# A change to a kernel

A Trainium2 kernel in raw Bass. Each change is traced through the code before it is run; then its result is given, and at the end why.

## The inputs

From the reference program:

~~~python
D_MODEL = 1024
BATCH = 1
SEQ = 512
DEPTH = 1
DSA_PATTERNS = ((128, 1), (512, 4), (2048, 16))
DSA_GROUPS = 3
DSA_HEADS = 8
DSA_HEAD_DIM = 64
DSA_WIDTH = DSA_HEADS * DSA_HEAD_DIM
DSA_BLOCK = 128
ROPE_THETA = 10000.0
GDN_HEADS = 8
GDN_KEY_DIM = 64
GDN_VAL_DIM = 64
GDN_K_WIDTH = GDN_HEADS * GDN_KEY_DIM
GDN_V_WIDTH = GDN_HEADS * GDN_VAL_DIM
GDN_CONV = 4
GDN_CHUNK = 64
NORM_EPS = 1e-6
IN_SIZES = (
    DSA_GROUPS * 3 * DSA_WIDTH,
    DSA_WIDTH,
    2 * GDN_K_WIDTH + GDN_V_WIDTH,
    GDN_V_WIDTH,
    GDN_HEADS,
    GDN_HEADS,
    D_MODEL,
    D_MODEL,
)
IN_WIDTH = sum(IN_SIZES)
GRID_W = 64
CTX_LEN = 256
HEAD_DIM = D_MODEL // 16
A_HEADS = 4
B_HEADS = 4
C_HEADS = 8
A_WIDTH = A_HEADS * HEAD_DIM
B_WIDTH = B_HEADS * HEAD_DIM
C_WIDTH = C_HEADS * HEAD_DIM
MIX_WIDTH = A_WIDTH + B_WIDTH + C_WIDTH
HGRN_CHUNK = 16
HGRN_F_FLOOR = 1e-20
RWKV_W_RANK = 64
RWKV_A_RANK = 64
RWKV_G_RANK = 128
RWKV_LN_EPS = 64e-5
NA_WIN_ROWS = 8
NA_WIN_COLS = 16
def setup_inputs(seed=0):
    out = dict(first_inputs(seed))
    for name, value in second_inputs(seed + 1).items():
        if name != "x":
            out[name + "_2"] = value
    return out
def setup_inputs(seed=0):
    import zlib
    import numpy as np
    out = dict(_drawn_inputs(seed))
    spreads = {}
    factors = {'gdn_norm_w': 3.034,
     'ctx_2': 13.748,
     'norm1_gain_2': 8.0,
     'norm2_gain_2': 37.808,
     'b_ada_2': 2.973,
     'hgrn_gn_gain_2': 64.0,
     'rwkv_w_up_2': 30.384,
     'rwkv_a0_2': 8.0,
     'rwkv_kk_scale_2': 200.0,
     'rwkv_k_a_2': 8.0,
     'rwkv_ln_gain_2': 200.0,
     'rwkv_ln_bias_2': 200.0,
     'na_q_gain_2': 64.0,
     'na_k_gain_2': 64.0,
     'na_rpb_2': 200.0,
     'b_router_group_2': 64.0,
     'b_router_expert_2': 64.0,
     'c_ctx_2': 6.438,
     'rwkv_w0_2': 8.0}
    for name, (base, spread) in spreads.items():
        noise = np.random.default_rng([zlib.crc32(name.encode()), seed]).standard_normal(out[name].shape)
        drawn = base * np.exp(spread * noise) if base else spread * noise
        out[name] = jnp.asarray(drawn.astype(out[name].dtype))
    for name, factor in factors.items():
        out[name] = (out[name] * factor).astype(out[name].dtype)
    return out
~~~

## The kernel

This version passes the check below. Parts that the changes do not touch are left out, as marked.

~~~python
import math
from contextlib import ExitStack
import numpy as np
import concourse.bass as bass
from concourse import mybir
F32 = mybir.dt.float32
ALU = mybir.AluOpType
ACT = mybir.ActivationFunctionType
AX = mybir.AxisListType
P = 128
S = 512
CTX = 256
T2 = CTX + S
D = 1024
KD = D // P
TT = S // P
# ... lines 17 to 19 left out
N_EXP = 32
N_GRP = 4
EPG = N_EXP // N_GRP
D_EXP = 512
FT = D_EXP // P
# ... lines 25 to 29 left out
class Item:
    def __init__(self, segs, values):
        self.segs, self.values = segs, values
class Chain:
    def __init__(self, eng, sem):
        self.eng, self.sem, self.n = eng, sem, 0
# ... lines 36 to 39 left out
class Stage:
    FIRST, SET = 124, 62
    turn = 0
    def __init__(self, nc, name, *sems):
        self.nc, self.name, self.sems, self.ctx = nc, name, sems, ExitStack()
    def __enter__(self):
        nc, s = self.nc, Kept()
        assert len(self.sems) <= self.SET
# ... lines 48 to 64 left out
class Program:
    def __init__(self, sems, **engines):
        self.sems, self.engines = list(sems), engines
# ... lines 68 to 70 left out
    for share, prog in parts:
# ... lines 72 to 93 left out
    for share, prog in parts:
# ... lines 95 to 105 left out
class Stream:
    N = 3
    def __init__(self, nc, ring, tiles, wider):
        self.ring, self.tiles, self.at, self.extra = ring, tiles, 0, None
        self.slot = [g % (self.N + 1) if g < wider else (g - wider) % self.N for g in range(len(tiles))]
        self.before = [max((b for b in range(g) if self.slot[b] == self.slot[g]), default=None) for g in range(len(tiles))]
        self.nth = [self.slot[:g + 1].count(self.slot[g]) for g in range(len(tiles))]
        self.landed = [nc.alloc_semaphore(f"landed{i}") for i in range(self.N + 1)]
        self.used = nc.alloc_semaphore("used")
# ... lines 115 to 137 left out
class Pairs:
    SEMS = ["halved", "folded", "prod", "copied", "added"]
    def __init__(self, nc, K, at, source, folds, banks, plain=0, ready=None):
        self.nc, self.K, self.at, self.source, self.folds, self.banks, self.plain, self.ready = nc, K, at, source, folds, banks, plain, ready
# ... lines 142 to 258 left out
    def copy(self, eng, sem, q, i, raw, shape=None, unit=1):
# ... lines 260 to 267 left out
    def add(self, eng, sem, q, i, raw, shape=None, unit=1):
# ... lines 269 to 288 left out
def woven(gens):
    waiting = [(next(g), i, g) for i, g in enumerate(gens)]
    while waiting:
        at, i, g = min(waiting)
        waiting.remove((at, i, g))
        after = next(g, None)
        if after is not None:
            waiting.append((max(at, after), i, g))
# ... lines 297 to 319 left out
class Tile:
    def __init__(self, outs, func=ACT.Copy):
        self.outs, self.func = outs, func
def projection(nc, K, h, tiles, banks, emptied=None, free=None, by_vector=False):
# ... lines 324 to 397 left out
        for i, (to, of) in enumerate(pieces):
# ... lines 399 to 402 left out
        for to, of in ((cos, consts["cos1"]), (sin, consts["sin1"])):
# ... lines 404 to 406 left out
        for to, of in late:
# ... lines 408 to 449 left out
def roots(nc, eng, sem, K, bank, n_tok, slot, done):
    rstd = K.rstd[:, slot, :n_tok]
    nc.scalar.activation(rstd, K.psum[:, bank, :n_tok], ACT.Ln, scale=1.0 / D, bias=K.eps).then_inc(sem["rooted"], 1)
    eng.wait_ge(sem["rooted"], done + 1)
    nc.scalar.activation(rstd, rstd, ACT.Exp, scale=-0.5).then_inc(sem["rooted"], 1)
def context_norm(nc, K, a, ctx, square, out, gain, shift, bank):
# ... lines 456 to 474 left out
    def vector(eng, sem):
        link = Chain(eng, sem["v"])
        for k in range(KD):
# ... lines 478 to 481 left out
            link(nc.vector.scalar_tensor_tensor(out(k), ctx[:, k], gain[:, k:k + 1], K.rstd[:, 1, :CTX], ALU.mult, ALU.mult))
            nc.vector.tensor_scalar(out(k), out(k), shift[:, k:k + 1], None, ALU.add)
    return Program(["loaded", "squared", "used", "rooted", "v"], sync=sync, scalar=scalar, tensor=tensor, vector=vector)
def two_norms(nc, K, x, out, gain, gain2, shift, sums, both):
    r1, r12 = K.rstd[:, 0], K.rstd[:, 1]
# ... lines 487 to 509 left out
            nc.vector.scalar_tensor_tensor(out(k), x[:, k], both[:, k:k + 1], r12, ALU.mult, ALU.mult).then_inc(sem["scaled"], 1)
        for k in range(KD):
            yield 0.5 + 0.05 * k
            nc.vector.scalar_tensor_tensor(x[:, k], x[:, k], gain[:, k:k + 1], r1, ALU.mult, ALU.mult)
    return Program(["rooted", "scaled", "v"], scalar=scalar, vector=vector)
def token_rows(nc, K, x, h_tok, pre, gain, gain_row, count1, weights):
    NB, HALF = 4, KD // 2
    bank = lambda g: (0, 2, 3, 5)[g % NB]
# ... lines 518 to 524 stand in the diff
        weights.request(eng, 2 * weights.EARLY)
    def gpsimd(eng, sem):
        yield 0.0
        nc.gpsimd.tensor_scalar(count1, K.count, 1.0, None, ALU.add)
    def tensor(eng, sem):
        yield 0.0
        for g in range(len(groups) + 2):
            if g >= NB:
# ... lines 533 to 542 left out
    def scalar(eng, sem):
        yield 0.0
        for g in range(len(groups) + 2):
            eng.wait_ge(sem["turned"], g + 1)
            if g < len(groups):
                t, h = groups[g]
                m = nc.scalar.activation(h_tok[:, t, h * HALF * P:(h + 1) * HALF * P], K.psum[:, bank(g)], ACT.Copy, scale=pre.rate[:, t:t + 1])
            else:
                m = nc.scalar.activation(gain_row[g - len(groups)], K.psum[:, bank(g)], ACT.Copy)
            m.then_inc(sem["copied"], 1)
    return Program(["turned", "copied"], sync=sync, gpsimd=gpsimd, tensor=tensor, scalar=scalar)
def roped(nc, K, h, out, cos, sin, diffs, folds, raws, banks):
# ... lines 555 to 572 left out
    def scalar(eng, sem):
        def swap(t):
# ... lines 575 to 578 left out
            for p0 in range(0, P, quarter):
                to = p0 ^ quarter
                m = nc.scalar.activation(K.tmp[to:to + quarter, t % 2], of[p0:p0 + quarter], ACT.Copy)
# ... lines 582 to 595 left out
    def vector(eng, sem):
        def turn(t):
# ... lines 598 to 605 left out
            nc.vector.tensor_tensor(K.tmp[:, t % 2], K.tmp[:, t % 2], sin, ALU.mult).then_inc(sem["turned"], 1)
# ... lines 607 to 680 left out
def rope(nc, K, tiles, n, cos, sin, banks, regrouped, loads):
# ... lines 682 to 686 left out
        for to, of in loads:
# ... lines 688 to 694 left out
    def vector(eng, sem):
        for t, x in enumerate(tiles):
# ... lines 697 to 701 left out
            nc.vector.tensor_tensor(own(K.tmp[:, t % 2, :n]), own(K.psum[:, banks[t % nb], :n]), of_tables(sin), ALU.mult).then_inc(sem["read"], 1)
# ... lines 703 to 710 left out
    top = stat[:, 0:4 * nseg].rearrange("p (s h g) -> p s h g", s=2, h=2)
# ... lines 712 to 845 left out
    top = sb("d_top", [P, 2, 2])
# ... lines 847 to 950 left out
def dilated_join(nc, K, z, order, far, stat, far_stat, gated, banks):
    low, den = stat[:, 0], stat[:, 1]
    cols = lambda x: x.rearrange("p t h -> p (t h)")
    def tensor(eng, sem):
        yield 0.0
        for t in range(TT):
            rows = slice(32 * t, 32 * t + 32)
# ... lines 958 to 980 left out
    def vector(eng, sem):
# ... lines 982 to 999 left out
        for m in range(4):
            yield 0.48 + 0.14 * m
            eng.wait_ge(sem["spread"], m + 1)
            tmp = K.tmp[:, m % 2]
# ... lines 1004 to 1011 left out
def first_block(nc, K, a, x1):
    top = ExitStack()
    def sb(name, shape, stack=top):
        return stack.enter_context(nc.sbuf_tensor(name, shape, F32))
    h = sb("h1", [P, KD, S])
    K.stream.extra = sb("wring4", [P, KD * P])[:]
    K.gdn_gain = sb("gdn_gain", [P, S])
    held = ExitStack()
    def hold(name, shape):
        return held.enter_context(nc.sbuf_tensor(name, shape, F32, side="right"))
# ... lines 1022 to 1049 left out
        return nc.alloc_sbuf_tensor(name, shape, F32, side="right")
    K.vecs2, K.rows2, K.reset = sb("vecs2", [P, N_VECS2]), sb("rows2", [P, 768]), sb("reset", [P, T2])
# ... lines 1052 to 1056 left out
    K.cond, K.b_ada, K.norm1, K.norm2 = take(16), take(48), take(8), take(8)
    K.hlb, K.mu, K.rw, K.na_gain, K.desc, K.eps_ln = take(8), take(9), take(18), take(2), take(8), take(1)
    K.count, K.one_row = take(SLOTS), take(N_EXP)
    K.mod, K.gains = sb("mod", [P, 48, 2]), sb("gains", [P, 3, KD])
def second_inputs(nc, K):
    K.far, K.inputs = ExitStack(), ExitStack()
    K.nqkv = [K.far.enter_context(nc.sbuf_tensor(n, shape, F32, side="right"))
              for n, shape in (("n_q", [P, 4, S]), ("n_k", [P, 4, T2]), ("n_v", [P, NCH, 512]))]
    K.h2 = K.inputs.enter_context(nc.sbuf_tensor("h2", [P, KD, T2], F32, side="right"))
# ... lines 1066 to 1100 left out
def merge_stage(nc, K, a, h, x1, spare, gatedB, merged):
    ph = ExitStack()
    def sb(name, shape):
        return ph.enter_context(nc.sbuf_tensor(name, shape, F32))
# ... lines 1105 to 1107 left out
    after = {}
# ... lines 1109 to 1116 left out
    with Stage(nc, "merge", "gated", "taken", "v", *two.SEMS, *[f"ada{j}" for j in range(ADA_SLOTS)],
# ... lines 1118 to 1120 left out
        def _(sync):
# ... lines 1122 to 1137 left out
            sync.dma_start(x1[:], a["xT"]).then_inc(K.x_again, 16)
# ... lines 1139 to 1199 left out
        def _(dve):
            link = Chain(dve, sem["v"])
            def modulate(g):
# ... lines 1203 to 1205 left out
                nc.vector.tensor_tensor(K.mod[:, 16 * g:16 * g + 16].rearrange("p (j q) c -> p q j c", q=4), ps, over_heads(bias, 2), ALU.add).then_inc(sem["modded"], 1)
# ... lines 1207 to 1329 left out
class Logits:
    def __init__(self, nc, stack, gain, shift):
        n = KD * (2 * N_LOGITS + 1)
        small = stack.enter_context(nc.sbuf_tensor("m_small", [P, n + 3 * N_LOGITS + 1 + 2 * TT], F32, side="right"))
        self.wr = small[:, 0:KD * N_LOGITS].rearrange("p (k n) -> p k n", k=KD)
        self.gained = small[:, KD * N_LOGITS:n].rearrange("p (k n) -> p k n", k=KD)
        self.base, self.br = small[:, n:n + N_LOGITS], small[:, n + N_LOGITS:n + 2 * N_LOGITS]
        n += 2 * N_LOGITS
        self.last = small[:, n:n + N_LOGITS + 1]
        n += N_LOGITS + 1
        self.rate, self.std = small[:, n:n + TT], small[:, n + TT:n + 2 * TT]
        self.gain, self.shift = gain, shift
N_LOGITS, LOGITS, BACK = 36, 3, 4
def last_project(nc, K, a, wide, mix_r, x, gain, mixed, weights, pre, loads):
    acc, raw, n_lg = K.rstd[:, 1], K.tmp[:N_LOGITS + 1, 0], N_LOGITS + 1
    bank = lambda t: t if t < 5 else t - 5
    def sync(eng, sem):
        yield 0.0
        for to, of in loads:
# ... lines 1349 to 1355 stand in the diff
        eng.wait_ge(sem["small"], 16 * len(loads))
        for k in range(KD):
            m = nc.tensor.matmul(K.psum[:, 6, :N_LOGITS], pre.shift[:, k:k + 1].broadcast_to([P, P]), pre.wr[:, k], start=(k == 0), stop=(k == KD - 1))
        m.then_inc(sem["shifted"], 1)
        yield 1.0
        eng.wait_ge(mixed, 1)
        eng.wait_ge(sem["loaded"], 16 * KD)
# ... lines 1363 to 1372 left out
        for k in range(KD):
            eng.wait_ge(sem["taken"], k + 1)
            nc.tensor.matmul(K.psum[:n_lg, LOGITS], pre.gained[:, k], x[:, k], start=(k == 0), stop=False)
        eng.wait_ge(sem["added"], KD - 2)
        nc.tensor.matmul(K.psum[:n_lg, LOGITS], pre.last, acc, start=False, stop=False)
        eng.wait_ge(sem["squared"], KD)
        nc.tensor.matmul(K.psum[:n_lg, LOGITS], pre.last, K.tmp[:, (KD - 1) % 2], start=False, stop=True).then_inc(sem["logits"], 1)
# ... lines 1380 to 1383 left out
    def gpsimd(eng, sem):
        yield 0.0
        nc.gpsimd.memset(pre.gained, 0.0).then_inc(sem["gained"], 1)
        nc.gpsimd.memset(pre.last, 0.0).then_inc(sem["zeroed"], 1)
        eng.wait_ge(sem["zeroed"], 1)
        nc.gpsimd.memset(pre.last[:, N_LOGITS:], 1.0).then_inc(sem["gained"], 1)
        eng.wait_ge(sem["small"], 16 * len(loads))
        eng.wait_ge(sem["gained"], 1)
        nc.gpsimd.tensor_tensor(pre.gained[:, :, :N_LOGITS], pre.wr, over_heads(pre.gain, N_LOGITS), ALU.mult).then_inc(sem["gained"], 1)
    def vector(eng, sem):
        def add(t):
# ... lines 1395 to 1397 left out
            nc.vector.tensor_tensor(acc, acc, K.tmp[:, t % 2], ALU.add).then_inc(sem["added"], 1)
        yield 1.0
        for t in range(KD):
            eng.wait_ge(sem["done"], t + 1)
            nc.vector.scalar_tensor_tensor(x[:, t], K.psum[:, bank(t)], gain[:, t:t + 1], x[:, t], ALU.mult, ALU.add).then_inc(sem["taken"], 1)
            if t == 0:
                eng.wait_ge(sem["shifted"], 1)
                nc.vector.tensor_tensor(pre.base, K.psum[:, 6, :N_LOGITS], pre.br, ALU.add)
            if t >= 2:
                add(t - 1)
    def scalar(eng, sem):
        yield 1.0
        for t in range(KD):
# ... lines 1411 to 1413 left out
            nc.scalar.activation(acc if t == 0 else K.tmp[:, t % 2], x[:, t], ACT.Square).then_inc(sem["squared"], 1)
# ... lines 1415 to 1417 left out
        nc.scalar.activation(pre.rate, K.psum[:, BACK, 0:TT * n_lg].rearrange("p (t n) -> p t n", n=n_lg)[:, :, N_LOGITS], ACT.Ln,
                             scale=1.0 / D, bias=K.eps).then_inc(sem["rooted"], 1)
        eng.wait_ge(sem["rooted"], 1)
        nc.scalar.activation(pre.rate, pre.rate, ACT.Exp, scale=-0.5)
# ... lines 1422 to 1424 left out
    shape = list(ap.shape) + [n]
# ... lines 1426 to 1431 left out
class Seeds:
    def __init__(self, rep, own, x, t):
        self.rep, self.own, self.x, self.t = rep, own, x, t
SEED, FIRST_LEVEL, PRELUDE = 8, 3, 0.4
def invert(nc, K, at, xt, n_batch, early, work, lanes, banks, seeds, seed_banks, apart):
# ... lines 1437 to 1441 left out
    top = LEVELS - 1
# ... lines 1443 to 1446 left out
    lots = 2 if apart else 1
    n_it = 4 * n_batch // lots
    rows = range(SEED - 2, -1, -1) if upper else range(1, SEED)
# ... lines 1450 to 1459 left out
    total, pre = len(steps), PRELUDE
    def when(x):
        return pre + (1 - pre) * min(1.0, x / total)
    def gpsimd(eng, sem):
        yield 0.0
        nc.gpsimd.tensor_copy(seeds.x[:], over_rows(eye, lots * n_it)).then_inc(sem["eyed"], 1)
# ... lines 1466 to 1539 left out
    def scalar(eng, sem):
        yield 0.0
        nc.scalar.activation(xt[lh, :, :, eh], own[lh].unsqueeze(1).unsqueeze(1).broadcast_to([HD, n_batch, 4, HD]), ACT.Copy, scale=0.0)
        for s, (b, lv, lane) in enumerate(steps):
            yield when(s + 0.5)
            eng.wait_ge(sem["y"], s + 1)
            if s == 0:
                eng.wait_ge(sem["laid"], lots)
# ... lines 1548 to 1616 left out
def invert_stage(nc, K, name, at, xt, n_batch, early, work, seeds, lanes=4):
# ... lines 1618 to 1620 left out
def head_norm(nc, K, x, nt, nh, gain, square, stat, bias=None, eps=None, ready=None):
# ... lines 1622 to 1648 left out
def head_norm_stage(nc, K, name, x, nt, nh, gain, square, stat, bias=None, eps=None):
    weave(nc, name, head_norm(nc, K, x, nt, nh, gain, square, stat, bias, eps))
def rms(nc, K, tiles, n, gains, mean, banks, after=2.5, early=1.0):
# ... lines 1652 to 1654 left out
    def scalar(eng, sem):
        for group in groups:
            for t in group:
# ... lines 1658 to 1660 left out
                nc.scalar.activation(K.tmp[:, t % 2, :n(t)], tiles[t], ACT.Square).then_inc(sem["squared"], 1)
# ... lines 1662 to 1668 left out
    def tensor(eng, sem):
        for t in range(nt):
# ... lines 1671 to 1674 left out
            nc.tensor.matmul(root(t), K.head_ones, K.tmp[:, t % 2, :n(t)], start=True, stop=True).then_inc(sem["summed"], 1)
    def vector(eng, sem):
        for t, x in enumerate(tiles):
            yield min(1.0, (t - t % 4 + after + early) / nt)
            eng.wait_ge(sem["rooted"], t + 1)
            nc.vector.scalar_tensor_tensor(x, root(t), gains[t], x, ALU.mult, ALU.mult).then_inc(sem["scaled"], 1)
    return Program(["squared", "summed", "logged", "rooted", "scaled"], scalar=scalar, tensor=tensor, vector=vector)
def l2(nc, K, tiles, n, gains, floor, banks):
    nb, nt = len(banks), len(tiles)
    def scalar(eng, sem):
        for t, x in enumerate(tiles):
# ... lines 1686 to 1689 left out
            nc.scalar.activation(K.tmp[:, t % 2, :n(t)], x, ACT.Square).then_inc(sem["squared"], 1)
# ... lines 1691 to 1695 left out
    def tensor(eng, sem):
        for t, x in enumerate(tiles):
# ... lines 1698 to 1701 left out
            nc.tensor.matmul(K.psum[:, banks[t % nb], :n(t)], K.head_ones, K.tmp[:, t % 2, :n(t)], start=True, stop=True).then_inc(sem["summed"], 1)
    def vector(eng, sem):
        for t, x in enumerate(tiles):
# ... lines 1705 to 1712 left out
            nc.vector.scalar_tensor_tensor(x, r, gains[t], x, ALU.mult, ALU.mult).then_inc(sem["scaled"], 1)
# ... lines 1714 to 1744 left out
def gdn_rows(nc, K, g, beta, g_scr, Gt, wide, qkv, q_e, kb_e, row_e, banks):
# ... lines 1746 to 1750 left out
    def tensor(eng, sem):
# ... lines 1752 to 1756 left out
        for i in range(8):
# ... lines 1758 to 1765 left out
            ins.then_inc(sem[("rows", "betas")[which]], 1)
    def scalar(eng, sem):
        for m in range(4):
            yield 0.33 + 0.16 * m
            eng.wait_ge(sem["rows"], m + 1)
# ... lines 1771 to 1910 left out
def gated_delta(nc, K, a, h, diffs, x1, join, held, gatedA, gatedB, merged):
    ph = ExitStack()
    def sb(name, shape, stack=ph):
        return stack.enter_context(nc.sbuf_tensor(name, shape, F32))
# ... lines 1915 to 1955 left out
        (30, projection(nc, K, h, zs, (4, 4, 5, 5), emptied=K.z_emptied, by_vector=True)),
        (82, merge_first(nc, K, h, gatedA, merged, K.rstd, gatedB, (6, 7)))), table=LOG_EXP)
# ... lines 1958 to 2014 left out
        for to, of in loads:
# ... lines 2016 to 2026 left out
class Projected:
    def __init__(self):
        self.contexts = (0, 1, 5, 6)
# ... lines 2030 to 2066 left out
        K.hx.sem = sem
# ... lines 2068 to 2087 left out
        K.hx.sem = sem
# ... lines 2089 to 2103 left out
        K.hx.sem = sem
# ... lines 2105 to 2195 left out
def turns(nc, K, jobs, emit, banks, taken=None):
# ... lines 2197 to 2226 left out
        shape = [P, 2, S // (2 * b), b]
# ... lines 2228 to 2378 left out
def hgrn(nc, K, h2, mix, others, x1):
    ph = ExitStack()
    def sb(name, shape, stack=ph):
        return stack.enter_context(nc.sbuf_tensor(name, shape, F32))
# ... lines 2383 to 2409 left out
NA_BLOCKS, NA_COLS, NA_KEYS, NA_FIRST = 4, 16, 32, (0, 8, 24, 32)
# ... lines 2411 to 2417 left out
        for to, of in loads:
# ... lines 2419 to 2430 left out
def neighbourhood(nc, K, q, k, v, vw, mix, table, none, s_sb, pt_sb, stat):
# ... lines 2432 to 2451 left out
    def take(p, ps, inverse, link):
        to = by_column(mix[:, p % 4])[:, p // 4]
        rows = lambda x: x.rearrange("p (r n) -> p r n", n=NA_COLS)
# ... lines 2455 to 2599 left out
        (8, rwkv_gates(nc, K, p_mix, up_w, g_T, bank)), over=50)
def rwkv(nc, K, ph, p_mix, kk, v_T, g_T, up_w, mix, filler, rep):
    def sb(name, shape, stack=ph):
        return stack.enter_context(nc.sbuf_tensor(name, shape, F32))
# ... lines 2604 to 2610 left out
def rwkv_end(nc, K, y, mean, sq, extra, g, mix, banks):
    stat = mean[:, 16:32]
    heads = lambda x: x.rearrange("p t (h d) -> p (t h) d", d=HD)
    side = lambda x, m: x[:, :, m * P:(m + 1) * P]
    def vector(eng, sem):
# ... lines 2616 to 2628 left out
        for m in range(2):
# ... lines 2630 to 2634 left out
            nc.vector.tensor_tensor(ym, ym, side(extra, m), ALU.add).then_inc(sem["gated"], 1)
# ... lines 2636 to 2664 left out
def rwkv_direction(nc, K, d, up_w, r_, k_, p_mix, kk, v_T, bonus, y, filler, rep, end):
    ph = ExitStack()
    def sb(name, shape, stack=ph):
        return stack.enter_context(nc.sbuf_tensor(f"r{d}_{name}", shape, F32))
# ... lines 2669 to 2694 left out
def rwkv_rates(nc, K, d, up_w, p_mix, kk, k_, kd, ak, lw, ci, ce, e_tot, bias, bonus, banks):
    rows = slice(d * HD, (d + 1) * HD)
# ... lines 2697 to 2747 left out
def rwkv_decays(nc, K, kk, r_, kd, ak, lw, ci, ce, at, kke, koT, re, e_tot, banks, scores):
    share = 12 / 54
# ... lines 2750 to 2768 left out
    def scalar(eng, sem):
# ... lines 2770 to 2776 left out
        rest = scores.engines["scalar"](eng, sem)
# ... lines 2778 to 2986 left out
def rwkv_scores(nc, K, d, r_, kk, kd, ak, both, bias, at, bt, cd, spare, small, banks):
# ... lines 2988 to 2997 left out
    slots = len(banks) // 2
# ... lines 2999 to 3071 left out
    def tensor(eng, sem):
        for u, (j, kt) in enumerate(units):
# ... lines 3074 to 3079 left out
            if u >= slots:
                eng.wait_ge(sem["taken"], u - slots + 1)
                if units[u - slots][1] == 0:
                    eng.wait_ge(sem["corner"], units[u - slots][0] + 1)
# ... lines 3084 to 3105 left out
def router(nc, K, pre, lg, both, rank, weights, cnt, scr, bank, totals):
# ... lines 3107 to 3110 left out
    one = [scr[:, :, 56 + i] for i in range(8)]
# ... lines 3112 to 3174 left out
SLOTS = 64
N_EXTRA = 2 * S // SLOTS
STORED = N_EXP - 4
def place(nc, K, link, ready, bank, scr, pos, weights, kept, share, lots, lots_i, n_lots, pscr):
    fg, f1, f2 = picks(scr)
    q, r, t1, choice = (pscr[:, i] for i in range(4))
    cnt, more, base, t32 = (pscr[:, 4, :, i] for i in range(4))
    m = pscr[:, 5:9].rearrange("p a e t -> p (a e t)").rearrange("p (x e) -> p x e", e=N_EXP)
    m2 = pscr[:, 9:13].rearrange("p a e t -> p (a e t)").rearrange("p (x e) -> p x e", e=N_EXP)
    x = K.count[:, 0:N_EXTRA]
    last = S // SLOTS - 1
    over_tokens = lambda ap: ap.unsqueeze(1).broadcast_to([P, N_EXP, TT])
    link(nc.vector.tensor_scalar(r.rearrange("p e t -> p (e t)"), K.psum[:, bank, 0:N_EXP * TT], -1.0, None, ALU.add))
    link(nc.vector.tensor_scalar(q, r, float(SLOTS), None, ALU.is_lt))
    link(nc.vector.memset(q[:, STORED:], 0.0))
    link(nc.vector.tensor_scalar(t32, K.count[:, 0:N_EXP], float(SLOTS), None, ALU.mult))
    link(nc.vector.tensor_tensor(t1, r, over_heads(t32, TT), ALU.add))
    link(nc.vector.tensor_tensor(t1, t1, q, ALU.mult))
    link(nc.vector.tensor_scalar(more, cnt, float(SLOTS), None, ALU.is_gt))
    for j in range(2, last + 1):
        link(nc.vector.scalar_tensor_tensor(more, cnt, float(SLOTS * j), more, ALU.is_gt, ALU.add))
    yield
    for i, f in enumerate((f1, f2)):
        link(chosen(nc, choice, f, fg))
        for of, to in ((t1, pos), (q, kept)):
            link(nc.vector.tensor_tensor(r, choice, of, ALU.mult))
            link(nc.vector.tensor_reduce(t32[:, 0:TT], r.rearrange("p e t -> p t e"), AX.X, ALU.add))
            if to is pos:
                link(nc.vector.tensor_copy(pos[:, i], t32[:, 0:TT]))
            else:
                link(nc.vector.tensor_tensor(kept[:, i], t32[:, 0:TT], weights[:, i], ALU.mult))
# ... lines 3206 to 3212 left out
    link(nc.vector.tensor_copy(n_lots, base[:, N_EXP - 1:N_EXP]))
# ... lines 3214 to 3220 left out
    link(nc.vector.tensor_reduce(lots[:, 1], m2, AX.X, ALU.add))
    link(nc.vector.tensor_tensor(m2, m, over_rows(K.count[:, 0:N_EXP], N_EXTRA), ALU.mult))
    link(nc.vector.tensor_reduce(lots[:, 0], m2, AX.X, ALU.add))
    link(nc.vector.tensor_tensor(lots[:, 1], x, lots[:, 1], ALU.subtract))
    link(nc.vector.tensor_scalar(lots[:, 1], lots[:, 1], 1.0, None, ALU.add))
    nc.vector.tensor_copy(lots_i[:], lots[:, 0]).then_inc(ready, 1)
def experts(nc, K, a, x1, mod, gains, out, result, expert_w, pre):
    RANKS = 7
    ph = ExitStack()
    gain_row = K.rows2[:, 0:512], K.reset[:, 0:512]
    def sb(name, shape, stack=ph, dt=F32):
        return stack.enter_context(nc.sbuf_tensor(name, shape, dt))
    h_tok = sb("m_htok", [P, TT, D])
    rank = sb("m_rank", [P, N_EXP, TT])
    weights, kept, share = sb("m_weights", [P, 2, TT]), sb("m_kept", [P, 2, TT]), sb("m_share", [P, N_EXP, TT])
    pos = sb("m_pos", [P, 2, TT], dt=mybir.dt.uint32)
    lots, lots_i = sb("m_lots", [P, 2, N_EXTRA]), sb("m_lots_i", [P, N_EXTRA], dt=mybir.dt.int32)
# ... lines 3238 to 3258 stand in the diff
        half = lambda x, s, dh: (self.tile, KD, slice(s * FT, (s + 1) * FT), x[dh])
        self.tiles = []
        for e in range(0, N_EXP, 2):
            self.tiles += [part(e + s, h) for s in range(2) for h in range(2)]
            self.tiles += [[half(a["w_down"][e + s], s, dh) for s in range(2)] for dh in range(2)]
        count = [0] * self.N
        self.full = []
        for c, parts in enumerate(self.tiles):
# ... lines 3267 to 3273 stand in the diff
    def wait(self, eng, c):
        eng.wait_ge(self.landed[c % self.N], self.full[c])
    def tile(self, c, k):
        slot = c % self.N
        if slot == 2 * self.EARLY:
            return self.x1[:]
# ... lines 3280 to 3291 stand in the diff
def lot_select(nc, K, W, s, rank_e, slots):
    return nc.vector.tensor_tensor(W.sel[:, :, s], over_heads(rank_e, SLOTS), over_rows(slots, TT), ALU.is_equal)
def lot_gather(nc, K, W, h_tok, both, ks=range(KD)):
    n = 2 * SLOTS if both else SLOTS
    for k in ks:
        for t in range(TT):
            at = (k % 4) * P
            m = nc.tensor.matmul(K.psum[:, GATHER + k // 4, at:at + n], h_tok[:, t, k * P:(k + 1) * P],
                                 W.sel[:, t].rearrange("p s n -> p (s n)")[:, :n], start=(t == 0), stop=(t == TT - 1))
    return m
def gathered_copy(nc, K, W, pre, n, ks):
    for k in ks:
        at = (k % 4) * P
        m = nc.scalar.activation(W.xg[:, k].rearrange("p s n -> p (s n)")[:, :n], K.psum[:, GATHER + k // 4, at:at + n], ACT.Identity,
                                 scale=pre.gain[:, k:k + 1], bias=pre.shift[:, k:k + 1])
    return m
def lot_up(nc, K, W, s, weights, first=0):
    for k, w in enumerate(weights, first):
        for i in range(2):
            m = nc.tensor.matmul(K.psum[i * SLOTS:(i + 1) * SLOTS, UP + s], W.xg[:, k, s], w[i], start=(k == 0), stop=(k == KD - 1))
    return m
def lot_gate(nc, K, W, s):
    return nc.scalar.activation(W.sg[s][SLOTS:], K.psum[0:SLOTS, UP + s], ACT.Silu)
def lot_hide(nc, K, W, s):
    return nc.vector.tensor_tensor(W.hid[s * SLOTS:(s + 1) * SLOTS], W.sg[s][SLOTS:], K.psum[SLOTS:, UP + s], ALU.mult)
def lots_turn(nc, K, W):
    for f in range(FT):
        m = nc.tensor.transpose(K.psum[:, TURN, f * P:(f + 1) * P], W.hid[:, f * P:(f + 1) * P], K.ident[:])
    return m
def lots_down(nc, K, W, dh, weights):
    for f in range(FT):
        for s, w in enumerate(weights):
            at = slice(s * SLOTS, (s + 1) * SLOTS)
            m = nc.tensor.matmul(K.psum[at, DOWN + dh], W.hid_t[:, f, at], w[:, f], start=(f == 0), stop=(f == FT - 1))
# ... lines 3326 to 3337 stand in the diff
    with Stage(nc, "moe", "selected", "half", "gathered", "xcopied", "gated", "made", "turned", "tcopied", "rcopied", "stored", "placed",
               "ready", "shared", "sturned", "scopied", "laid", "joined", "weighed", "summed", "piled", "added", "out",
               "m_loaded", "m_selected", "m_gathered", "m_xcopied", "m_upped", "m_gated", "m_hidden", "m_shared", "m_turned", "m_tcopied",
               "m_downed", "m_rcopied", "m_piled", "m_over", "m_v", *[f"soft{i}" for i in range(2 * TT)]) as st:
        sem = st.sem
        used, per = weights.used, 6
        def further(eng, body):
            eng.wait_ge(sem["ready"], 1)
            n = eng.value_load(n_lots[0:1, 0:1], min_val=0, max_val=N_EXTRA)
# ... lines 3347 to 3350 left out
        def _(sync):
            for c in range(weights.N, per * pairs):
                sync.wait_ge(used, c - weights.N + 1)
                weights.request(sync, c)
            def body(x):
                sync.wait_ge(used, per * pairs)
                e = sync.value_load(lots_i[0:1, bass.ds(x, 1)], min_val=0, max_val=N_EXP - 1)
                sync.dma_start(w_lo, expert_weights(a["w_in"][:, 0], e)).then_inc(sem["m_loaded"], 16)
                sync.dma_start(w_hi, expert_weights(a["w_in"][:, 1], e)).then_inc(sem["m_loaded"], 16)
                for dh in range(2):
                    sync.dma_start(wd[:, dh * FT:(dh + 1) * FT], expert_weights(a["w_down"][:, dh], e)).then_inc(sem["m_loaded"], 16)
# ... lines 3362 to 3372 left out
        def _(pool):
# ... lines 3374 to 3376 left out
            for t in range(TT):
                for i in range(2):
                    pool.indirect_dma_start(fetched[i][:, t], None, result, bass.IndirectOffsetOnAxis(ap=pos[:, i, t:t + 1], axis=0)).then_inc(sem[f"soft{2 * t + i}"], 16)
        @st.block.tensor
        def _(pe):
            def gather(i):
# ... lines 3383 to 3385 left out
                lot_gather(nc, K, W, h_tok, True, range(KD // 2)).then_inc(sem["half"], 1)
                if i >= 1:
                    turn(i - 1)
                lot_gather(nc, K, W, h_tok, True, range(KD // 2, KD)).then_inc(sem["gathered"], 1)
            def up(i, s):
# ... lines 3391 to 3393 left out
                for h in range(2):
# ... lines 3395 to 3397 left out
                    lot_up(nc, K, W, s, [(w[:, k], w[:, FT + k]) for k in range(FT)], FT * h).then_inc(used, 1)
# ... lines 3399 to 3403 left out
            def down(i, dh):
# ... lines 3405 to 3409 left out
                lots_down(nc, K, W, dh, [w[:, 0:FT], w[:, FT:]]).then_inc(used, 1)
# ... lines 3411 to 3414 left out
            def pile(j, n, bank, share):
                t, h = ends[j]
                return nc.tensor.matmul(K.psum[:, bank], share[:n, t * P:(t + 1) * P], W.rows[:n, h * 512:(h + 1) * 512], start=True, stop=True)
            def lay():
                pe.wait_ge(sem["rcopied"], 2 * last)
                pe.wait_ge(sem["scopied"], 2)
                for j in range(len(ends)):
                    if j >= len(before):
                        pe.wait_ge(sem["joined"], j - len(before) + 1)
                    pile(j, P, before[j % len(before)], shares[0]).then_inc(sem["laid"], 1)
            def finish(h):
                pe.wait_ge(sem["rcopied"], 2 * last + 1 + h)
                for j in range(h * TT, h * TT + TT):
# ... lines 3428 to 3431 left out
                    pile(j, P, piles[j], shares[1]).then_inc(sem["piled"], 1)
# ... lines 3433 to 3453 left out
            def body(x):
                pe.wait_ge(sem["m_selected"], x + 1)
                pe.wait_ge(sem["added"], x * KD + KD)
                lot_gather(nc, K, W, h_tok, False).then_inc(sem["m_gathered"], 1)
                pe.wait_ge(sem["m_loaded"], x * 64 + 64)
                pe.wait_ge(sem["m_xcopied"], x + 1)
                lot_up(nc, K, W, 0, [(w[:, k], w[:, FT + k]) for w in (w_lo, w_hi) for k in range(FT)]).then_inc(sem["m_upped"], 1)
# ... lines 3461 to 3463 left out
                turn_shares(SLOTS, GATHER).then_inc(sem["m_turned"], 1)
# ... lines 3465 to 3474 left out
        def _(act):
            act.preload_act_table_set(SILU)
            def copy(i):
# ... lines 3478 to 3480 left out
                gathered_copy(nc, K, W, pre, P, range(KD // 2)).then_inc(sem["xcopied"], 1)
                act.wait_ge(sem["gathered"], i + 1)
                gathered_copy(nc, K, W, pre, P, range(KD // 2, KD)).then_inc(sem["xcopied"], 1)
            copy(0)
            for i in range(pairs):
                if 1 <= i < last:
                    act.wait_ge(sem["rcopied"], 2 * i)
                    act.dma_start(result[(i - 1) * P:i * P, :], W.rows[:]).then_inc(sem["stored"], 16)
# ... lines 3489 to 3496 left out
                nc.scalar.activation(W.hid_t[:].rearrange("p f n -> p (f n)"), K.psum[:, TURN], ACT.Copy).then_inc(sem["tcopied"], 1)
                if i < last:
                    copy(i + 1)
                if i + 1 in late:
                    n = late.index(i + 1)
                    act.wait_ge(sem["sturned"], n + 1)
                    nc.scalar.activation(shares[n], K.psum[:, 7], ACT.Copy).then_inc(sem["scopied"], 1)
            def body(x):
                act.wait_ge(sem["m_gathered"], x + 1)
                gathered_copy(nc, K, W, pre, SLOTS, range(KD)).then_inc(sem["m_xcopied"], 1)
# ... lines 3507 to 3510 left out
                nc.scalar.activation(W.hid_t[:, :, :SLOTS], K.psum[:, TURN].rearrange("p (f n) -> p f n", f=FT)[:, :, :SLOTS], ACT.Copy).then_inc(sem["m_tcopied"], 1)
            further(act, body)
        @st.block.vector
        def _(dve):
            def select(i):
# ... lines 3516 to 3519 left out
                for s in range(2):
                    lot_select(nc, K, W, s, rank[:, 2 * i + s], slots).then_inc(sem["selected"], 1)
# ... lines 3522 to 3528 left out
            def fetch(t):
                for i in range(2):
# ... lines 3531 to 3535 left out
                    nc.vector.scalar_tensor_tensor(total[:, t], fetched[i][:, t], kept[:, i, t:t + 1], total[:, t], ALU.mult, ALU.add).then_inc(sem[("weighed", "summed")[i]], 1)
# ... lines 3537 to 3540 left out
            rest = place_rest(Chain(dve, sem["placed"]), sem["ready"])
            select(0)
            select(1)
            for i in range(pairs):
# ... lines 3545 to 3552 left out
                if i + 1 in late:
                    dve.wait_ge(sem["gathered"], i + 2)
                    weigh_slots(W.sel[:], share[:, 2 * i + 2:2 * i + 4].rearrange("p e t -> p t e")).then_inc(sem["shared"], 1)
                if i + 2 < pairs:
                    select(i + 2)
                next(rest, None)
                if 1 <= i < last:
                    dve.wait_ge(sem["stored"], 16 * i)
                for dh in range(2):
# ... lines 3562 to 3565 left out
                    rows_half(nc, K, W, dh, P, gain_row).then_inc(sem["rcopied"], 1)
# ... lines 3567 to 3574 left out
            first, own = W.sg[1][:, SLOTS:SLOTS + 1], W.sg[1][:, :SLOTS]
            def body(x):
                e = dve.value_load(lots_i[0:1, bass.ds(x, 1)], min_val=0, max_val=N_EXP - 1)
                nc.vector.tensor_scalar(first, lots[:, 1, bass.ds(x, 1)], float(SLOTS), None, ALU.mult).then_inc(sem["m_v"], 1)
                dve.wait_ge(sem["m_v"], x * 2 + 1)
                nc.vector.tensor_scalar(own, slots, first, None, ALU.add).then_inc(sem["m_v"], 1)
                dve.wait_ge(sem["m_v"], x * 2 + 2)
                lot_select(nc, K, W, 0, rank[:, bass.ds(e, 1), :].rearrange("p o t -> p (o t)"), own).then_inc(sem["m_selected"], 1)
                dve.wait_ge(sem["m_gathered"], x + 1)
                weigh_slots(W.sel[:, :, 0], share[:, bass.ds(e, 1), :].rearrange("p o t -> p (o t)")).then_inc(sem["m_shared"], 1)
# ... lines 3585 to 3587 left out
                rows_half(nc, K, W, 0, SLOTS, gain_row)
                rows_half(nc, K, W, 1, SLOTS, gain_row).then_inc(sem["m_rcopied"], 1)
# ... lines 3590 to 3594 left out
def second_block(nc, K, a, x1, out):
    ph = ExitStack()
    def sb(name, shape, stack=ph):
        return stack.enter_context(nc.sbuf_tensor(name, shape, F32))
    mod, gains = K.mod, K.gains
    with ExitStack() as p1:
        mix_h = sb("mix_h", [P, 2, S], p1)
        far, inputs, pr, pn = K.far, K.inputs, ExitStack(), ExitStack()
        h2, (q, k, v) = K.h2, K.nqkv
        hgrn(nc, K, h2, mix_h, (q, k, v), x1)
        late = sb("late", [P, 7168], p1)
        of_late = lambda lo, hi, n: late[:, lo:hi].rearrange("p (t n) -> p t n", n=n)
# ... lines 3607 to 3612 stand in the diff
        with ExitStack() as p4:
            px = sb("px", [P, 2, T2 + 3], p4)
            cos, sin = K.rstd[:, 0], K.rstd[:, 1]
            loads = [(window[:], a["na_window"]), (table[:], a["na_table"]),
                     (up_w[:], a["rw_up"]), (K.halves, a["levelc"]), (rep[:], a["rep"])]
            tiles = [q[:, m] for m in range(4)] + [k[:, m, CTX:] for m in range(4)] + [k[:, m, 0:CTX] for m in range(4)]
            weave(nc, "rp", rwkv_projections(nc, K, h2, p_mix, px, diffs, folds, range(4)), neighbourhood_tables(nc, K, loads, table, window, none), in_turn(
# ... lines 3620 to 3625 left out
            weave(nc, "na", neighbourhood(nc, K, q, k, v, vw, mix_n, table, none, s_sb, pt_sb, stat),
                  rwkv_early(nc, K, p_mix, kk, v_T, g_T, up_w, 7))
        pn.close()
        far.close()
        K.ring_stack.close()
        ring = sb("wo_ring", [P, 2, 6, P], pr)
        gain = mod[:, 16:24, 0]
# ... lines 3633 to 3639 stand in the diff
        pr.close()
    experts(nc, K, a, x1, mod, gains, out, result, expert_w, pre)
    ph.close()
N_VECS2 = 16 + 48 + 8 + 8 + 8 + 9 + 18 + 2 + 8 + 1 + SLOTS + N_EXP
def build(nc, a, out):
    Stage.turn = 0
    K = Kept()
    top = ExitStack()
    def sb(name, shape):
        return top.enter_context(nc.sbuf_tensor(name, shape, F32))
    K.psum = top.enter_context(nc.psum_tensor("psum", [P, 8, 512], F32))
    K.const = const = sb("const", [P, 8, P])
    K.ident, K.ones, K.head_ones, K.rot, K.upto, K.before, K.from_, K.after = (const[:, i] for i in range(8))
    K.level = sb("level", [P, LEVELS, P])
    K.halves = K.level[:].rearrange("p l n -> p (l n)")[:, :8 * HD].rearrange("p (l n) -> p l n", n=HD)
    K.levelc = K.halves
    K.tmp, K.rstd, K.stat = sb("tmp", [P, 2, S]), sb("rstd", [P, 2, S]), sb("stat", [P, 8])
    K.vecs = vecs = sb("vecs", [P, 2 * KD + 48 + 16 + 1])
    K.vec_norm, K.vec_fnorm = vecs[:, 0:KD], vecs[:, KD:2 * KD]
    K.conv = vecs[:, 2 * KD:2 * KD + 48].rearrange("p (t j) -> p t j", j=4)
    K.dt_bias, K.a_log = vecs[:, 2 * KD + 48:2 * KD + 56], vecs[:, 2 * KD + 56:2 * KD + 64]
    K.eps = vecs[:, 2 * KD + 64:2 * KD + 65]
    x1 = sb("x1", [P, KD, S])
    second_buffers(nc, K)
    K.ring_stack = ExitStack()
    K.exp_landed, K.exp_used = [nc.alloc_semaphore(f"expert{i}") for i in range(ExpertWeights.N)], nc.alloc_semaphore("expert_used")
    ring = K.ring_stack.enter_context(nc.sbuf_tensor("wring", [P, Stream.N, KD * P], F32, side="right"))
# ... lines 3667 to 3671 left out
    K.stream = Stream(nc, ring, w1[:24] + values + w1[24:28] + w1[28:40] + w1[40:44] + merges[0] + merges[1] + outs
                      + w2[2:6] + w2[0:2] + w2[15:23] + w2[23:27] + w2[27:31] + w2[8:14] + w2[6:8] + w2[14:15],
                      24 + len(values) + 4 + 12 + 4 + len(merges[0]) + len(merges[1]) + len(outs))
    K.h_emptied, K.z_emptied, K.z_gated, K.mixed, K.x_again, K.weighted, K.tables, K.normed, K.h2_ready = (
        nc.alloc_semaphore(n) for n in ("h_emptied", "z_emptied", "z_gated", "mixed", "x_again", "weighted", "tables", "normed", "h2_ready"))
    K.hx = Projected()
    first_block(nc, K, a, x1)
    second_block(nc, K, a, x1, out)
# ... lines 3680 to 3688 left out
def rows(v):
    return np.ascontiguousarray(np.broadcast_to(v.reshape(1, -1), (P, v.size)))
def constants():
# ... lines 3692 to 3695 left out
    const = np.stack([i == j, np.ones((P, P)), i // HD == j // HD, rot, i <= j, i < j, i >= j, i > j], 1)
    low = []
    for lv in range(LEVELS):
        b = 2 << lv
        low.append((i // b == j // b) & (i % b < b // 2) & (j % b >= b // 2))
    level = np.stack([m | m.T for m in low], 1)
# ... lines 3702 to 3716 left out
def second_arrays(c, ctx, c_ctx, norm1_gain, norm2_gain, w_ada, b_ada, w_in, w_out, hgrn_lb_logits, hgrn_gn_gain,
# ... lines 3718 to 3752 left out
    pos = np.arange(S)
# ... lines 3754 to 3789 left out
~~~

## The check

Each version is built for the chip and then run in the instruction-level simulator with its race detector on. The run must end, and the outputs must be finite and agree with the reference within bounds. A version can fail by a data race, a semaphore race, a deadlock, NaN or inf, wrong values, a read of memory that it has not written, or a refusal by the build. The simulator fills memory that was never written with NaN and refuses most reads of bytes that still belong to an earlier tile. The race detector takes semaphore waits and drains, with what follows from them, as order. Queue order serves between TensorE's matmuls and transposes, except in the row-tile case below; on another engine it does not order a compute instruction's write after an earlier compute instruction's read, whatever the distance. It also counts as data races, when nothing orders them, two engines on one PSUM bank and 32-partition quadrant, reads included; two matmuls from different row tiles of one tiling mode into one bank and quadrant; and two Pool instructions in which different Q7 cores both read or both write the same 16 partitions, the cores being counted from each operand's start partition. A wait on an engine's compute instruction covers its earlier compute instructions. Most reads of SBUF or PSUM bytes last written under another tensor's name are refused, padding included.

## Change 1, to the kernel above

~~~diff
--- before.py
+++ after.py
@@ -518,7 +518,7 @@
     groups = [(t, h) for t in range(TT) for h in range(2)]
     def sync(eng, sem):
         yield 0.0
-        for c in range(weights.EARLY, 2 * weights.EARLY):
+        for c in range(weights.SOON, 2 * weights.EARLY):
             weights.request(eng, c)
         yield 0.9
         eng.wait_ge(sem["turned"], len(groups))
@@ -1349,7 +1349,7 @@
             eng.dma_start(to, of).then_inc(sem["small"], 16)
         for t in range(KD):
             eng.dma_start(wide[:, t], a["wo2"][t][:, 2:4]).then_inc(sem["loaded"], 16)
-        for c in range(weights.EARLY):
+        for c in range(weights.SOON):
             weights.request(eng, c)
     def tensor(eng, sem):
         yield 0.1
@@ -3238,21 +3238,25 @@
     n_lots = sb("m_nlots", [P, 1], dt=mybir.dt.int32)
     held = ExitStack()
     scr, pscr, count1 = sb("m_scr", [P, TT, 64], held), sb("m_pscr", [P, 13, N_EXP, TT], held), sb("m_count1", [P, SLOTS], held)
+    W = ExpertBuffers(nc, K, held)
     expert_w.rest(nc, held)
     with ExitStack() as p2:
         lg, both = sb("m_lg", [P, TT, N_LOGITS], p2), sb("m_both", [P, N_EXP, TT], p2)
         weave(nc, "n4", token_rows(nc, K, x1, h_tok, pre, mod[:, 40:48, 0], gain_row, count1[:], expert_w),
               router(nc, K, pre, lg, both[:], rank[:], weights, pscr[:, 4, :, 0], scr, RANKS, 1))
     with ExitStack() as p2:
-        W = ExpertBuffers(nc, K, p2)
+        W.rest(nc, K, p2)
         slot_work = lambda link, ready: place(nc, K, link, ready, RANKS, scr, pos, weights, kept, share[:], lots, lots_i, n_lots[:], pscr)
-        experts_stage(nc, K, a, h_tok, rank, result, W, expert_w, count1[:], slot_work, pos, kept, share, lots, lots_i, n_lots, gain_row, out, pre)
+        experts_stage(nc, K, a, h_tok, rank, result, W, expert_w, count1[:], slot_work, pos, kept, share, lots, lots_i, n_lots, gain_row, out, pre,
+                      pscr[:].rearrange("p a e t -> p (a e t)")[:, :S])
     held.close()
     ph.close()
 class ExpertWeights:
-    N, EARLY = 9, 4
-    def __init__(self, nc, K, a, stack, x1):
-        self.rings = [stack.enter_context(nc.sbuf_tensor("m_ring0", [P, self.EARLY, KD * D_EXP], F32, side="right"))]
+    N, EARLY, SOON = 9, 4, 6
+    def __init__(self, nc, K, a, stack, x1, room):
+        self.room = room
+        self.rings = [stack.enter_context(nc.sbuf_tensor("m_ring0", [P, self.EARLY, KD * D_EXP], F32, side="right")),
+                      nc.alloc_sbuf_tensor_at("m_ring1", [P, self.EARLY, KD * D_EXP], F32, offset=room)]
         self.x1 = x1
         self.landed, self.used = K.exp_landed, K.exp_used
         part = lambda e, h: [(self.tile, KD, slice(0, KD), a["w_in"][e, h])]
@@ -3267,7 +3271,8 @@
             count[c % self.N] += 16 * len(parts)
             self.full.append(count[c % self.N])
     def rest(self, nc, stack):
-        self.rings.append(stack.enter_context(nc.sbuf_tensor("m_ring1", [P, self.EARLY, KD * D_EXP], F32)))
+        assert nc.sbuf_base <= self.room
+        stack.enter_context(nc.sbuf_tensor("m_room", [P, (self.room - nc.sbuf_base) // 4 + self.EARLY * KD * D_EXP], F32))
     def request(self, eng, c):
         for tile, k, at, of in self.tiles[c]:
             eng.dma_start(tile(c, k)[:, at], of).then_inc(self.landed[c % self.N], 16)
@@ -3280,12 +3285,12 @@
         return self.rings[slot // self.EARLY][:, slot % self.EARLY].rearrange("p (k n) -> p k n", k=k)
 class ExpertBuffers:
     def __init__(self, nc, K, stack):
-        def one(name, shape):
-            return stack.enter_context(nc.sbuf_tensor(f"m_{name}", shape, F32))
-        self.sel, self.xg = one("sel", [P, TT, 2, SLOTS]), one("xg", [P, KD, 2, SLOTS])
-        self.sg, self.hid = [K.rstd[:, 0], K.rstd[:, 1]], one("hid", [P, D_EXP])
-        self.pile = one("pile", [P, S])
-        self.hid_t, self.rows = one("hid_t", [P, FT, 2 * SLOTS]), K.tmp[:].rearrange("p a n -> p (a n)")
+        self.sel, self.xg = (stack.enter_context(nc.sbuf_tensor(f"m_{name}", shape, F32))
+                             for name, shape in (("sel", [P, TT, 2, SLOTS]), ("xg", [P, KD, 2, SLOTS])))
+        self.sg, self.rows = [K.rstd[:, 0], K.rstd[:, 1]], K.tmp[:].rearrange("p a n -> p (a n)")
+    def rest(self, nc, K, stack):
+        self.hid, self.pile = (stack.enter_context(nc.sbuf_tensor(f"m_{name}", shape, F32)) for name, shape in (("hid", [P, D_EXP]), ("pile", [P, S])))
+        self.hid_t = K.level[:].rearrange("p l n -> p (l n)")[:, :FT * 2 * SLOTS].rearrange("p (f n) -> p f n", f=FT)
 GATHER, UP, TURN, DOWN = 0, 2, 4, 5
 def expert_weights(w, e):
     return w[bass.ds(e, 1)].rearrange("o p k n -> (o p) k n")
@@ -3326,12 +3331,12 @@
     return m
 def rows_half(nc, K, W, dh, n, gain_row):
     return nc.vector.tensor_tensor(W.rows[:n, dh * 512:(dh + 1) * 512], K.psum[:n, DOWN + dh], gain_row[dh][:n], ALU.mult)
-def experts_stage(nc, K, a, h_tok, rank, result, W, weights, slots, place_rest, pos, kept, share, lots, lots_i, n_lots, gain_row, out, pre):
+def experts_stage(nc, K, a, h_tok, rank, result, W, weights, slots, place_rest, pos, kept, share, lots, lots_i, n_lots, gain_row, out, pre, scratch):
     pairs, last = N_EXP // 2, N_EXP // 2 - 1
     late = (last - 1, last)
     fetched = [weights.rings[1][:, i].rearrange("p (t d) -> p t d", t=TT) for i in (2, 3)]
     total = weights.x1[:].rearrange("p k n -> p (k n)").rearrange("p (t d) -> p t d", t=TT)
-    shares = W.pile[:], K.level[:].rearrange("p l n -> p (l n)")[:, :S]
+    shares = W.pile[:], scratch
     w_lo, w_hi, wd = (weights.tile(c, KD) for c in (0, 1, 2))
     ends = ((0, 0), (1, 0), (2, 0), (3, 0), (0, 1), (1, 1), (2, 1), (3, 1))
     before, piles = (0, 1, 7), (0, 1, 7, 2, 3, 4, 5, 0)
@@ -3607,6 +3612,7 @@
         mix_r, mix_n, kk = of_late(0, 1024, S), of_late(1024, 3072, S), of_late(3072, 4608, T2)
         v_T, g_T = of_late(4608, 6144, 256), of_late(6144, 7168, 256)
         diffs, folds = quarters(late[:, 0:4096].rearrange("p (i k n) -> p i k n", i=4, n=CTX)), of_late(4096, 6144, KD // 2 * P)
+        room = -(-nc.sbuf_base // 32) * 32
         p_mix, up_w = sb("p_mix", [P, 9, T2], pr), sb("r_up", [P, 3, 256], pr)
         rep = sb("r_rep", [P, SEED, P], pr)
         table, window, none = sb("n_table", [P, 3, 8, 2 * P], pn), sb("n_window", [P, 3, NA_KEYS], pn), sb("n_none", [P, CTX], pn)
@@ -3633,7 +3639,7 @@
         end = rwkv(nc, K, pr, p_mix, kk, v_T, g_T, up_w, mix_r,
                    lambda d: early_project(nc, K, a, ring, mix_h, mix_n, x1, gain, range(4 * d, 4 * d + 4), (6, 7)), rep)
         wide = sb("wo2", [P, KD, 2, P], pr)
-        expert_w, pre = ExpertWeights(nc, K, a, ph, x1), Logits(nc, ph, gains[:, 2], mod[:, 24:32, 0])
+        expert_w, pre = ExpertWeights(nc, K, a, ph, x1, room), Logits(nc, ph, gains[:, 2], mod[:, 24:32, 0])
         loads = [(pre.wr, a["w_router"]), (pre.br, a["b_router"])]
         result = nc.dram_tensor("expert_rows", (STORED * SLOTS, D), F32).ap()
         weave(nc, "po2", last_project(nc, K, a, wide, mix_r, x1, gain, K.mixed, expert_w, pre, loads), end, table=LOG_EXP)
~~~

### Trace

1. The hunks, in the diff's order:
 - `token_rows`: sync now requests c = 6, 7 instead of 4..7.
 - `last_project`: sync now requests c = 0..5 instead of 0..3.
 - `experts`: `W` (sel, xg) opens under `held` before n4, `W.rest` adds hid and pile, and a view of `pscr` goes to the stage.
 - `ExpertWeights`: `SOON = 6`; `m_ring1` is placed at `room` when the object is made; `rest` only reserves `m_room`.
 - `ExpertBuffers`: `hid_t` becomes a view of `K.level`.
 - `experts_stage`: `shares[1]` moves from `K.level` to `scratch`.
 - `second_block`: `room` is taken after `late` and before `p_mix`, then passed on.

2. Request counts. Stage po2 takes 0..5, n4 takes `range(6, 8)` and then `weights.request(eng, 2 * weights.EARLY)`, which is 8. The moe stage starts at `weights.N` = 9. Each of 0..8 is requested once, in ascending order. Each first use of a slot has its own `landed[c % 9]`, so `full` still matches. This closes.

3. Which bytes do requests 4 and 5 write? One slot is 8 * 512 * 4 = 16384 bytes. Slot 4 is ring1 index 0 and slot 5 is index 1, so they cover room+0 .. room+32768. The first tensors opened after `room` are `p_mix`, 9 * 768 * 4 = 27648 (to 27648), `up_w`, 3 * 256 * 4 = 3072 (to 30720), and `rep`, 8 * 128 * 4 = 4096 (to 34816). `wo_ring` opens in `pr` after those three and after `pn` has closed, so it begins at or past room+34816. `wide` is opened later still. The two slots touch `p_mix`, `up_w` and half of `rep`, and no byte of `wo_ring` or `wide`.

4. Does anything in po2 still use those three? `last_project` reads `wide`, `mix_r` (in `late`, below room), x1, `pre` (right side), tmp, rstd, `gain` (in `mod`) and the constants `K.eps` and `K.ident`. The other program is `end`, the result of `rwkv`. Its signature is `rwkv_end(nc, K, y, mean, sq, extra, g, mix, banks)`; neither `up_w` nor `rep` is a parameter. `g` is probably `g_T` and `mix` `mix_r`, both views of `late`. Where `y`, `mean`, `sq` and `extra` live is set in lines 2604 to 2610, which are left out. If one of them is a view of the first bytes of `p_mix`, the DMA would race with it; no printed line says so. Storage opened by `sb(..., stack=ph)` there lands past `wo_ring`.

5. Are earlier readers of `p_mix` finished? They sit in the weaves "rp" and "na" and in the rwkv direction stages, while the requests are issued inside the weave "po2". `wide` and ring0 already depend on such stage boundaries, though the code of `Stage` exit is left out. The printed lines show no new path that issues 4 or 5 before po2.

6. Does n4 or the moe stage put another tensor on slots 4 and 5? `m_room` starts at the current base and its size is (room - base) // 4 + 4 * 4096 floats, so it ends at room+65536 exactly. `lg`, `both`, and later `hid` and `pile` come after that. `m_room` is never written, so the bytes keep the name `m_ring1`. Requests 6 and 7 write room+32768 .. room+65536 in n4, after `pr` has closed and po2 is over.

7. Does `assert nc.sbuf_base <= self.room` hold? Let B be the base before `mix_h`. `mix_h` is 4096 and `late` 28672, so room = B + 32768 if hgrn returns its space. In `experts`:
 - h_tok 16384; rank 512 (16896); weights and kept 64 (16960); share 512 (17472); pos 32 (17504); lots 128 (17632); lots_i 64 (17696); n_lots padded to 32 (17728).
 - scr 1024 (18752); pscr 13 * 128 * 4 = 6656 (25408); count1 256 (25664); sel 2048 (27712); xg 4096 (31808).
 The sum 31808 is below 32768 with 960 spare, and 960 // 4 = 240 whole floats. Every size is a multiple of 32, so another padding to 32 changes nothing. The assertion holds.

8. Peak space in the moe stage. Before: 25664 + 65536 + 12288 = 103488 above B. After: 32768 + 65536 + 4096 = 102400. It shrinks by 1088. In n4: 98304 + 576 + 512 = 99392, below that peak. During po2, `m_ring1` ends at room+65536, B+98304, below the old peak beside the same right-side ring0, so it does not reach ring0. Space closes.

9. `hid_t` on `K.level`. It takes 4 * 128 = 512 floats, exactly the `[:, :S]` prefix that `shares[1]` used. Scalar writes it at `tcopied` of pair 0, earlier than the old write at i = 14. Who reads level meanwhile? `place` uses `K.count` and `pscr` in its printed lines, and the stage uses `K.ident`. The old wavefront users of level (halves, inverses, masks) belong to `gated_delta`, `hgrn` and `rwkv`. `lots_down` reads `hid_t` after the scalar write, and both are named `level`. It no longer overlaps `shares[1]`.

10. `shares[1]` on pscr 0..511 floats, that is `q`, `r`, `t1` and `choice`. Is `place` done by then? Scalar writes it in iteration i = 14 after `act.wait_ge(sem["sturned"], n + 1)` with n = 1. The matching `shared` increment is in vector iteration 14, ahead of that iteration's `next(rest, None)`. By then iterations 0..13 have made 14 calls. `place` shows one yield, and the omitted lines 3206 to 3212 and 3214 to 3220 number 14 at most; several are arithmetic between printed steps. `lots`, `lots_i` and `n_lots` come at its end. With a handful of yields it ends well before 14, and the completed vector operation behind `shared` covers the earlier pscr accesses. `m` and `m2` are pscr rows 5..12 and `cnt` is row 4, outside the view. The stage's reader is PE, as `share[:n, ...]`, after the scalar copy; the name is `m_pscr` for both. `held` stays open until after the stage.

11. `rings[1]` is also used for `fetched` at indices 2 and 3; the indices and slots are unchanged, and only the address moved. `total` stays on x1. `sel` and `xg`, opened early, are not touched in n4, and no line reads them before `lot_select` and `gathered_copy` write them. The allocation call takes an offset rounded up to 32, and the Trainium skill does not say how it treats overlap with open tensors.

12. Weighing. No printed line yields a certain fault. The riskiest access is the DMA of weights 4 and 5 over `p_mix`, `up_w` and `rep` beside `rwkv_end`. It is kept off live storage by the 34816 bytes ahead of `wo_ring` and by the separate `rwkv_end` arguments. A data race through a hidden `p_mix` view is the second possibility. The forecast is a pass.

Verdict before the run: it passes the check (chance of passing: 75 in 100).

### Result

The version passed the check. It also gave the right result on a Trainium2 chip.

## Why change 1 passed

A near version was refused by the build:

~~~text
AssertionError: ran out of SBUF while allocating tensor m_hid_t (dt.float32[128, 4, 128]); need 2048B, have 1920B (base=151552, top=153472)
  line 3646, in second_block: experts(nc, K, a, x1, mod, gains, out, result, expert_w, pre)
  line 3248, in experts: W.rest(nc, p2)
  line 3291, in rest: self.hid, self.pile, self.hid_t = (stack.enter_context(nc.sbuf_tensor(f"m_{name}", shape, F32))
  line 3291, in <genexpr>: self.hid, self.pile, self.hid_t = (stack.enter_context(nc.sbuf_tensor(f"m_{name}", shape, F32))
~~~

From that version to this one:

~~~diff
--- before.py
+++ after.py
@@ -3246,7 +3246,8 @@
               router(nc, K, pre, lg, both[:], rank[:], weights, pscr[:, 4, :, 0], scr, RANKS, 1))
     with ExitStack() as p2:
-        W.rest(nc, p2)
+        W.rest(nc, K, p2)
         slot_work = lambda link, ready: place(nc, K, link, ready, RANKS, scr, pos, weights, kept, share[:], lots, lots_i, n_lots[:], pscr)
-        experts_stage(nc, K, a, h_tok, rank, result, W, expert_w, count1[:], slot_work, pos, kept, share, lots, lots_i, n_lots, gain_row, out, pre)
+        experts_stage(nc, K, a, h_tok, rank, result, W, expert_w, count1[:], slot_work, pos, kept, share, lots, lots_i, n_lots, gain_row, out, pre,
+                      pscr[:].rearrange("p a e t -> p (a e t)")[:, :S])
     held.close()
     ph.close()
@@ -3288,7 +3289,7 @@
                              for name, shape in (("sel", [P, TT, 2, SLOTS]), ("xg", [P, KD, 2, SLOTS])))
         self.sg, self.rows = [K.rstd[:, 0], K.rstd[:, 1]], K.tmp[:].rearrange("p a n -> p (a n)")
-    def rest(self, nc, stack):
-        self.hid, self.pile, self.hid_t = (stack.enter_context(nc.sbuf_tensor(f"m_{name}", shape, F32))
-                                           for name, shape in (("hid", [P, D_EXP]), ("pile", [P, S]), ("hid_t", [P, FT, 2 * SLOTS])))
+    def rest(self, nc, K, stack):
+        self.hid, self.pile = (stack.enter_context(nc.sbuf_tensor(f"m_{name}", shape, F32)) for name, shape in (("hid", [P, D_EXP]), ("pile", [P, S])))
+        self.hid_t = K.level[:].rearrange("p l n -> p (l n)")[:, :FT * 2 * SLOTS].rearrange("p (f n) -> p f n", f=FT)
 GATHER, UP, TURN, DOWN = 0, 2, 4, 5
 def expert_weights(w, e):
@@ -3331,10 +3332,10 @@
 def rows_half(nc, K, W, dh, n, gain_row):
     return nc.vector.tensor_tensor(W.rows[:n, dh * 512:(dh + 1) * 512], K.psum[:n, DOWN + dh], gain_row[dh][:n], ALU.mult)
-def experts_stage(nc, K, a, h_tok, rank, result, W, weights, slots, place_rest, pos, kept, share, lots, lots_i, n_lots, gain_row, out, pre):
+def experts_stage(nc, K, a, h_tok, rank, result, W, weights, slots, place_rest, pos, kept, share, lots, lots_i, n_lots, gain_row, out, pre, scratch):
     pairs, last = N_EXP // 2, N_EXP // 2 - 1
     late = (last - 1, last)
     fetched = [weights.rings[1][:, i].rearrange("p (t d) -> p t d", t=TT) for i in (2, 3)]
     total = weights.x1[:].rearrange("p k n -> p (k n)").rearrange("p (t d) -> p t d", t=TT)
-    shares = W.pile[:], K.level[:].rearrange("p l n -> p (l n)")[:, :S]
+    shares = W.pile[:], scratch
     w_lo, w_hi, wd = (weights.tile(c, KD) for c in (0, 1, 2))
     ends = ((0, 0), (1, 0), (2, 0), (3, 0), (0, 1), (1, 1), (2, 1), (3, 1))
~~~

The easiest break was space. `m_room` fills the gap up to `room` and covers `m_ring1`, so anything opened afterwards sits above the ring. The near version opened three 2048-byte tensors there. Its message gives base=151552 once `m_hid` and `m_pile` stood and top=153472: 1920 bytes for a 2048-byte `m_hid_t`, 128 short. Here `self.hid_t = K.level[:]...` opens nothing, so 1920 bytes stay free. The rule, that left base and right top may not cross, is the message's.

That view takes the 512 floats which `shares[1]` used. `hid_t` is rewritten for each pair and share 1 must outlive the last turn, so `shares = W.pile[:], scratch` has to go with it. `scratch` is the first 512 floats of `pscr` (`q`, `r`, `t1`, `choice`). Scalar writes it only after `sturned` reaches 2, behind the `weigh_slots` of vector iteration 14 and so behind 14 calls of `next(rest, None)`; that `place` is finished by then rests partly on left-out lines.

The other risk is the early DMA. Slots 4 and 5 cover room to room+32768, inside the 34816 bytes of `p_mix`, `up_w` and `rep`. Because `room` is taken just before `p_mix`, `late`, with `mix_r`, stays below it. Where the arguments of `rwkv_end` lie is not printed.

The trace in hindsight. The forecast was right. Steps 8 and 9 decided it: the peak falls by 103488 - 102400 = 1088 bytes, and `hid_t` fits the old prefix of `level`. The message agrees: 151552 - 4096 - 65536 puts `room` at 81920. Step 8 never named the limit; the message does.

Steps 4 and 5 rested on left-out lines; the passing run settles both for the simulator. Step 10 guessed "a handful of yields": 14 unseen lines plus the shown yield do not by themselves bound it below 14 calls. The detector reported no race there. Step 7 assumed that hgrn returns its space; the assertion held in the run.

To carry over. When a ring is pinned at a fixed offset and its gap reserved, add what opens above it against the remaining top in bytes. When a buffer becomes a view of shared storage, check that the view's former user moves away and that the new home's last users are finished.
